# A change to a kernel

A Trainium2 kernel in raw Bass. Each change is traced through the code before it is run; then its result is given, and at the end why.

## The inputs

From the reference program:

~~~python
D_MODEL = 1024
BATCH = 1
SEQ = 512
DEPTH = 1
GRID_W = 64
CTX_LEN = 256
RET_HEADS = 4
RET_DK = 128
RET_DV = 128
RET_CHUNK = 128
WIN_HEADS = 8
WIN_KV_HEADS = 2
WIN_HEAD_DIM = 64
WINDOW = 128
WIN_BLOCK = 128
NA_HEADS = 8
NA_HEAD_DIM = 64
NA_ROWS_MAX = 8
NA_COLS = 16
N_EXPERTS = 16
EXPERT_HIDDEN = 1024
CAPACITY_FACTOR = 2
N_BRANCHES = 3
N_MOD = 6
ROPE_BASE = 10000.0
EPS = 1e-6
NEG_INF = -1e30
RET_QK = RET_HEADS * RET_DK
RET_V = RET_HEADS * RET_DV
WIN_Q = WIN_HEADS * WIN_HEAD_DIM
WIN_KV = WIN_KV_HEADS * WIN_HEAD_DIM
NA_W = NA_HEADS * NA_HEAD_DIM
IN_SPLITS = (('q_r', RET_QK), ('k_r', RET_QK), ('v_r', RET_V), ('g_r', RET_V),
             ('q_w', WIN_Q), ('k_w', WIN_KV), ('v_w', WIN_KV),
             ('q_n', NA_W), ('k_n', NA_W), ('v_n', NA_W),
             ('gates', N_BRANCHES * D_MODEL))
IN_COLS = 2 * RET_QK + 2 * RET_V + WIN_Q + 2 * WIN_KV + 3 * NA_W + N_BRANCHES * D_MODEL
KV_NAMES = ('k_r', 'v_r', 'k_w', 'v_w', 'k_n', 'v_n')
def setup_inputs(seed=0):
    out = dict(first_inputs(seed))
    for name, value in second_inputs(seed + 1).items():
        if name != "x":
            out[name + "_2"] = value
    return out
def setup_inputs(seed=0):
    import zlib
    import numpy as np
    out = dict(_drawn_inputs(seed))
    spreads = {}
    factors = {'b_mod': 2.985,
     'g_mix': 7.649,
     'g_ffn': 7.759,
     'ret_gn': 8.0,
     'win_sink': 8.0,
     'na_rpb': 8.0,
     'mla_q_norm_2': 8.0,
     'mla_kv_norm_2': 6.026,
     'gla_af_b_2': 5.416,
     'gla_ab_b_2': 5.725,
     'pool_scale_2': 4.481,
     'gla_af_w2_2': 3.973,
     'gla_ab_w2_2': 3.941,
     'gla_norm_2': 4.794}
    for name, (base, spread) in spreads.items():
        noise = np.random.default_rng([zlib.crc32(name.encode()), seed]).standard_normal(out[name].shape)
        drawn = base * np.exp(spread * noise) if base else spread * noise
        out[name] = jnp.asarray(drawn.astype(out[name].dtype))
    for name, factor in factors.items():
        out[name] = (out[name] * factor).astype(out[name].dtype)
    return out
~~~

## The kernel

This version passes the check below. Parts that the changes do not touch are left out, as marked.

~~~python
import concourse.bass as bass
from concourse import mybir
from contextlib import ExitStack
import numpy as np
P = 128
D = 1024
KT = D // P
CTX, SEQ = 256, 512
TOK = CTX + SEQ
TT = TOK // P
EPS = 1e-6
NE, CAP, FF = 16, 64, 1024
# ... lines 13 to 18 left out
IMG = ((CTX, SEQ),)
# ... lines 20 to 31 left out
    def cols(w, lead, name, c0, n):
        return [((name, t), w, lead, None, np.arange(c0 + t * P, c0 + t * P + P)) for t in range(n)]
# ... lines 34 to 169 left out
def program(nc, dram, scratch, out):
# ... lines 171 to 176 left out
    with ExitStack() as ctx:
# ... lines 178 to 196 left out
        def sem(name):
            if name not in sems:
                sems[name] = ctx.enter_context(nc.semaphore(name))
            return sems[name]
        psum_free = [sem(f"psum_free{i}") for i in range(3)]
        loaded = [sem(f"weights_loaded{i}") for i in range(NSLOT)]
        psum_full = sem("psum_full")
        group_no = {}
        def cols(*name):
            g = group_no[name]
            return psum[:, (g % 3) * 1024:(g % 3) * 1024 + 1024]
# ... lines 208 to 213 left out
        def area(at, n):
            assert at + n <= ARENA, (at, n, ARENA)
            return arena[:, at:at + n]
        def split(ap, **kw):
            (k, v), = kw.items()
            return ap.rearrange(f"p ({k} n) -> p {k} n", **kw)
        def bank_view(ps, chunks):
            if chunks is ALL:
                return split(ps, a=2)[:, :, 0:384]
            return ps[:, 0:SEQ]
# ... lines 224 to 254 left out
        class Eng:
            def __init__(self, e, name):
                self.e, self.name, self.seen, self.it, self.per = e, name, {}, None, {}
                self.made, self.last = {}, None
            def at(self, value, key):
                return value if self.it is None else self.it * self.per.get(key, 0) + value
            def next(self, name, n=1):
                self.seen[name] = self.seen.get(name, 0) + n
                return sem(name), self.at(self.seen[name], name)
            def upto(self, name, total):
                self.seen[name] = max(total, self.seen.get(name, 0))
                return sem(name), self.at(total, name)
            def sig(self, name, n=1):
                self.made[name] = self.made.get(name, 0) + n
                self.last = (sem(name), self.made[name], name)
                return sem(name), n
            def read(self, *name):
                g = group_no[name]
                self.last = (psum_free[g % 3], g // 3 + 1, "slot")
                return psum_free[g % 3], 1
            def own(self):
                s, v, key = self.last
                return s, self.at(v, key)
            def written(self, *name):
                return psum_full, self.at(group_no[name] + 1, "groups")
# ... lines 280 to 282 left out
            def begin(self, it, per):
                self.it, self.per, self.start = it, per, (dict(self.seen), dict(self.made))
            def end(self, turns):
                seen, made = self.start
# ... lines 287 to 290 left out
                for k, v in list(self.made.items()):
                    self.made[k] = v + (turns - 1) * (v - made.get(k, 0))
                self.it = None
        block = ctx.enter_context(nc.Block())
        YA, YB, YC = (area(i * 2048, 2048) for i in range(3))
# ... lines 296 to 305 left out
        rSq = split(area(RET + 15104, 2048), a=4)
        rRs = split(area(RET + 15104 + 2048, 2048), a=4)
        A3 = split(YA, a=4)
        WIN = 6144
        wQ = split(area(WIN, 2048), a=4)
        wK, wV = area(WIN + 2048, TOK), split(area(WIN + 2816, TOK), a=TT)
# ... lines 312 to 323 stand in the diff
        mMG = split(area(MRG + 8 * TOK, KT * TOK), a=KT)
        mHi = split(arena_parts[:, MRG:MRG + KT * TOK], a=KT)
        mLo = split(arena_parts[:, MRG + 8 * TOK:MRG + (8 + KT) * TOK], a=KT)
        mOUT = split(area(0, KT * TOK), a=KT)
        modRow = {"mod1": area(0, 6 * D), ("mod2", 0): area(MRG, 3 * D), ("mod2", 1): area(MRG, 3 * D)}
        nSq = split(area(ARENA - 4 * TOK, 3 * TOK), a=3)
# ... lines 330 to 382 left out
        def units(qts):
            return [(t, hh, qi) for t in range(4) for hh in range(2) for qi in range(len(qts))]
        ATT = {n: range(2) if n[0] == "mlac" else range(4) for n in PASSES}
        unit_base = {n: sum(8 * len(ATT[m]) for m in PASSES[:i]) for i, n in enumerate(PASSES)}
        def spans(name, qi):
            if name == "win":
                lo, hi = max(qi - 1, 0), min(qi + 1, 3)
# ... lines 390 to 392 left out
            return SEQ, [2, 3, 4, 5, 0, 1]
        @block.tensor
        def _(pe):
# ... lines 396 to 408 left out
            def refill(ins):
                if state["owed"]:
                    ins.then_inc(sem("weights_used"), state["owed"])
# ... lines 412 to 437 left out
            def weight_parts(*name):
# ... lines 439 to 441 left out
                pe.wait_ge(sem("tile_split"), i + 1)
# ... lines 443 to 458 left out
            def project_tokens(tiles, name):
                ps = [group(*name, p) for p in range(TT // 2)]
                for i, tile in enumerate(tiles):
# ... lines 462 to 473 left out
                    if i < len(tiles) - 1:
                        ins.then_inc(sem("token_tile_used"), 1)
                        state["token"] += 1
                        split_reader.append((sem("token_tile_used"), state["token"]))
# ... lines 478 to 503 left out
            def statistics(name, nk, chunks, sq, slots=3):
                ps = group("stat", name)
                for k in range(nk):
# ... lines 507 to 510 left out
                    if k < nk - 1:
                        ins.then_inc(sem("squares_used"), 1)
# ... lines 513 to 518 left out
            def attention(name, score, value, pw):
# ... lines 520 to 535 left out
                def outputs(i):
                    pe.wait_ge(*E.taken("T", name, i))
                    t, hh, qi = us[i]
                    o = psum[:, (6 + t % 2) * 512 + qi * P + hh * 64:(6 + t % 2) * 512 + qi * P + hh * 64 + 64]
                    _, tiles = spans(name, qi)
                    for b, kt in enumerate(tiles):
                        ins = mm(o, pT[:, i % 2, b * P:(b + 1) * P], value(t, hh, kt), b == 0,
                                 b == len(tiles) - 1)
                    ins.then_inc(sem("outputs_done"), 1)
                def back(t):
                    pe.wait_ge(*E.next("outputs_scaled"))
                    ps = group("O", name, t)
                    for qi in range(nq):
                        ins = flip(ps[:, qi * P:(qi + 1) * P], pO_[:, t % 2, qi * P:(qi + 1) * P])
# ... lines 550 to 578 left out
            for t in range(4):
                project_tile(("q_r", t), ("q_r", t), IMG, first=t == 0)
# ... lines 581 to 589 left out
            for t in range(4):
                project_tile(("g_r", t), ("g_r", t), IMG)
            pe.wait_ge(*E.next("rotated", 8))
# ... lines 593 to 602 left out
            def ret_values(h):
                ps = group("rY", h)
                for pr in range(3):
                    pe.wait_ge(*E.taken("rS", h, pr))
                    n = 3 * h + pr
                    for i in range(2):
                        kt = 2 * pr + i
                        ins = mm(ps[:, 0:SEQ], rV[:, kt, h * P:(h + 1) * P], rP[:, n % 4, i * 512:(i + 1) * 512],
# ... lines 611 to 615 left out
            for kind in ("mean", "var"):
                for h in range(4):
# ... lines 618 to 624 left out
                    ins = mm(ps[:, 0:SEQ], C("ones"), src, True, True)
                    ins.then_inc(psum_full, 1)
            for t in range(4):
                project_tile(("q_w", t), ("q_w", t), IMG)
# ... lines 629 to 636 left out
            ins.then_inc(psum_full, 1)
            split_reader.append((psum_full, state["g"]))
            done()
            for t in range(4):
                pe.wait_ge(*E.taken("q_w", t))
            rotations(("q_w",), C("rot_w"), lambda t: wQ[:, t, :], range(4))
# ... lines 643 to 653 stand in the diff
                    r.append((ps[:, 512 - L:512 - L + P], C("ident"), C("wleft"), False, qi == 3))
                if qi < 3:
                    r.append((ps[:, 512 - P:512], C("ident"), C("wright"), False, True))
                r.append((ps[:, 512:768], q, k[:, 0:CTX], True, True))
                return r
            attention("win", win_score, lambda t, hh, kt: wV[:, kt, hh * 64:hh * 64 + 64], attn_area(AT1))
            for t in range(4):
                project_tile(("q_n", t), ("q_n", t), IMG)
            for t in range(4):
                project_tile(("k_n", t), ("k_n", t), ALL)
            project_tokens([("v_n", i) for i in range(4)], ("v_n",))
            for t in range(4):
                pe.wait_ge(*E.taken("q_n", t))
                pe.wait_ge(*E.taken("k_n", t))
# ... lines 668 to 676 stand in the diff
                        (ps[:, 512:768], q, k[:, 0:CTX], True, True)]
            attention("na", na_score,
                      lambda t, hh, kt: nV[:, kt, (2 * t + hh) * 64:(2 * t + hh) * 64 + 64], attn_area(AT2))
            for n in ("win", "na"):
                pe.wait_ge(*E.taken("O", n, 3))
            pe.wait_ge(*E.next("retention_ready", 4))
            merge(0, IMG, [split(Y, a=4) for Y in (YA, YB, YC)], (), src0=CTX)
            w_out(0, lambda f: ("w_out", f), IMG)
            statistics("ffn", KT, IMG, nSq)
# ... lines 686 to 742 left out
            def pair(tag, named, j, following):
                g = state["g"] - 1
                def combine_step(e, k):
                    if e:
# ... lines 747 to 750 left out
                        mm(psum[:, (6 + f % 2) * 512:(7 + f % 2) * 512], eYE[:, f * P:(f + 1) * P],
                           arena[:, bass.ds(j * SEQ + (XP + 4096 - SEQ), SEQ)], True, True)\
                            .then_inc(sem("combine_product"), 1)
# ... lines 754 to 810 left out
            for l in LAYERS:
# ... lines 812 to 889 left out
                for t in range(2):
# ... lines 891 to 896 left out
                    if t == 0:
                        ins.then_inc(sem("squares_used"), 1)
# ... lines 899 to 922 left out
                pe.wait_ge(*E.next("rotated", 8))
# ... lines 924 to 957 left out
        def _(act):
# ... lines 959 to 973 left out
            def high():
                i = E.made.get("high_written", 0)
                n = split_tiles[i]
                act.wait_ge(loaded[n // 2 % NSLOT], 16 * (n // 2 // NSLOT + 1))
                if i >= 2:
                    act.wait_ge(*split_reader[i - 2])
                at = (n // 2 % NSLOT) * UNIT + (n % 2) * 1024
                act_(parts[:, i % 2, 0, :], ring[:, at:at + 1024], ACT.Copy).then_inc(*E.sig("high_written"))
# ... lines 982 to 986 left out
            def shift_in(mod, col, chunks, parted=True):
                for k in range(KT):
# ... lines 989 to 997 left out
                    act_(Hhi[:, k, :], H3[:, k, :], ACT.Copy).then_inc(*E.sig("hidden_high"))
            def evac(name, dst, chunks=None, n=None, func=ACT.Copy, rows=(0, P), ahead=False, **kw):
                if ahead:
                    high()
                act.wait_ge(*E.written(*name))
                ps = cols(*name)[rows[0]:rows[1], :]
                src = ps[:, 0:n] if chunks is None else bank_view(ps, chunks)
                act_(dst, src, func, **kw).then_inc(*E.read(*name))
            def attention(name, pw, sink=False, before=None):
# ... lines 1007 to 1009 left out
                def exps(i):
                    t, hh, qi = us[i]
                    L, _ = spans(name, qi)
                    col = (t % 2) * 8 + qi * 2 + hh
                    act.wait_ge(*E.next("negmax_ready"))
                    if sink:
                        h = t + 4 * hh
# ... lines 1017 to 1024 left out
                    act_(pP[:, i % 2, 0:L + CTX], ps[:, 512 - L:768], ACT.Exp,
                                bias=negmax[:, col:col + 1], accum_out=sums[:, col:col + 1]).then_inc(*E.read("S", name, i))
                exps(0)
                for i in range(len(us)):
                    if i + 1 < len(us):
                        exps(i + 1)
                    if i % 2:
# ... lines 1032 to 1036 left out
                        act_(pT[:, i % 2, 0:n], ps[:, 0:n], ACT.Copy).then_inc(*E.read("T", name, i))
            def gates(key, chunks):
                base = E.seen.get("merged_ready", 0)
                for f in range(0, KT, 2):
                    if f:
                        act.wait_ge(*E.upto("merged_ready", base + f))
                    for b in range(3):
                        for g in (f, f + 1):
                            high()
                            evac(("gate", key, b, g), tok_view(mSG[:, 2 * b + g % 2, :], chunks),
# ... lines 1047 to 1049 left out
                for k in range(KT):
                    act_(mHi[:, k, v], mMG[:, k, v], ACT.Copy).then_inc(*E.sig("merged_high"))
# ... lines 1052 to 1056 left out
            act_(lt2, lt1, ACT.Exp, scale=-1.0).then_inc(*E.sig("act_step"))
# ... lines 1058 to 1061 left out
            high()
            high()
            root(nRs)
            shift_in(modA, 0, ALL)
            for t in range(4):
                evac(("q_r", t), rQ[:, t, :], IMG, ahead=True)
            for t in range(4):
                evac(("k_r", t), tok_view(rK[:, t, :], ALL), ALL, ahead=True)
            token_evac(("v_r",), rV)
            for t in range(4):
                evac(("g_r", t), rSG[:, t, :], IMG, func=ACT.Silu, ahead=True)
            for h in range(4):
                act.wait_ge(*E.next("exponent_ready"))
                e = rE if h % 2 == 0 else YC[:, 0:DW]
                act_(e, e, ACT.Exp).then_inc(*E.sig("decay_ready"))
                if h:
                    evac(("rY", h - 1), A3[:, h - 1, :], n=512)
            evac(("rY", 3), A3[:, 3, :], n=512)
# ... lines 1080 to 1086 left out
            act_(tick[:, 0:1], C("eps"), ACT.Copy).then_inc(*E.sig("act_stage_done"))
            for t in range(4):
                evac(("q_w", t), wQ[:, t, :], IMG, scale=0.125, ahead=True)
            evac(("k_w",), tok_view(wK, ALL), ALL, ahead=True)
            evac(("v_w",), wV.rearrange("p a n -> p (a n)"), n=TOK, ahead=True)
            act.wait_ge(*E.next("dve_stage_done"))
            act.wait_ge(*E.next("pool_stage_done"))
            attention("win", attn_area(AT1), sink=True)
# ... lines 1095 to 1101 stand in the diff
            act.wait_ge(*E.next("dve_stage_done"))
            act.wait_ge(*E.next("pool_stage_done"))
            attention("na", attn_area(AT2))
            act.wait_ge(*E.own())
            act_(tick[:, 0:1], C("eps"), ACT.Copy).then_inc(*E.sig("act_stage_done"))
            act.wait_ge(*E.next("dve_stage_done"))
            act.wait_ge(*E.next("pool_stage_done"))
            gates(0, IMG)
            for f in range(KT - 2):
                high()
# ... lines 1112 to 1114 left out
            shift_in(modA, 24, IMG, parted=False)
            act.wait_ge(*E.own())
            act_(tick[:, 0:1], C("eps"), ACT.Copy).then_inc(*E.sig("act_stage_done"))
            act.wait_ge(*E.next("dve_stage_done"))
            act.wait_ge(*E.next("pool_stage_done"))
            for tt in (0, 2):
                evac(("HT", tt), eHT[:, tt, :], n=1024)
# ... lines 1122 to 1127 left out
            ins.then_inc(*E.read("router"))
            for q in (0, 2):
                evac(("PG", q), ePG[:, 2 * q:2 * q + 2, :].rearrange("p a n -> p (a n)"), n=1024)
            def pair(tag):
                evac((tag, "exp_gate"), eSG, n=1024, func=ACT.Silu)
                evac((tag, "HF", 0), eHF[:, 0:4, :].rearrange("p a n -> p (a n)"), n=512)
                evac((tag, "exp_down"), eYE, n=1024)
# ... lines 1135 to 1141 left out
            for l in LAYERS:
                own = ALL if l == 0 else IMG
# ... lines 1144 to 1150 left out
                high()
                high()
# ... lines 1153 to 1155 left out
                for t in range(2):
                    evac(("gq", l, t), tok_view(gQ[:, t, :], own), own, scale=0.125, ahead=True)
                for t in range(2):
                    evac(("gk", l, t), tok_view(gK[:, t, :], ALL), ALL, ahead=True)
                token_evac(("gv", l), gV)
                evac(("small", l), tok_view(gSM, ALL), ALL, ahead=True)
# ... lines 1162 to 1170 left out
                act_(flat, flat, ACT.Exp, scale=-1.0).then_inc(*E.sig("act_step"))
# ... lines 1172 to 1175 left out
                act_(expT.rearrange("p (a b) -> p a b", b=1), last, ACT.Exp, scale=1.0 / 16)\
                    .then_inc(*E.sig("chunk_decay_ready"))
                for t in range(2):
                    evac(("mq", l, t), tok_view(mRaw[:, t, :], own), own, ahead=True)
                act.wait_ge(*E.next("key_exponents"))
                act_(flat, flat, ACT.Exp, scale=1.0 / 16).then_inc(*E.sig("key_decays"))
                for d in range(2):
                    for cp in range(3):
                        at = d * 1536 + cp * 512
                        evac(("KT", l, d, cp), gKT[:, at:at + 512], n=512)
                def chunk_exps(c):
                    QI, QS, KS, _ = gChunk(c % 2)
                    act.wait_ge(*E.next("chunk_exponents"))
                    act_(QS, QS, ACT.Exp, scale=1.0 / 16)
                    ks = KS.rearrange("p d t s n -> p (d t s n)")
                    act_(ks, ks, ACT.Exp, scale=1.0 / 16)
                    act_(QI, gB[:, :, c * P:(c + 1) * P], ACT.Exp, scale=1.0 / 16)\
                        .then_inc(*E.sig("chunk_decays"))
                chunk_exps(OWN_CHUNKS[l][0])
                for c in OWN_CHUNKS[l]:
# ... lines 1196 to 1201 left out
                    act_(y, src, ACT.Copy).then_inc(*E.read("Y", l, c))
# ... lines 1203 to 1214 left out
                act_(tick[:, 0:1], C("eps"), ACT.Copy).then_inc(*E.sig("act_stage_done"))
                act.wait_ge(*E.next("dve_stage_done"))
                act.wait_ge(*E.next("pool_stage_done"))
                act_(mKR[64:96, :], gSM[64:96, :], ACT.Copy).then_inc(*E.sig("rope_key_ready"))
# ... lines 1219 to 1238 left out
                act_(tick[:, 0:1], C("eps"), ACT.Copy).then_inc(*E.sig("act_stage_done"))
# ... lines 1240 to 1248 left out
                for g in range(4):
# ... lines 1250 to 1255 left out
                    if l == 0:
                        act_(pX[:, x0 + 8:x0 + 8 + CTX], ps[:, 0:CTX], ACT.Copy)
                        act_(pX[:, x0 + 280:x0 + 408], ps[:, CTX:384], ACT.Copy)
                        act_(pX[:, x0 + 408:x0 + 792], ps[:, 512:896], ACT.Copy).then_inc(*E.read("px", l, g))
                    else:
                        act_(pX[:, x0 + 280:x0 + 792], ps[:, 0:SEQ], ACT.Copy).then_inc(*E.read("px", l, g))
# ... lines 1262 to 1270 left out
        def _(dve):
# ... lines 1272 to 1274 left out
            def inverse_std(name, rs, width, chunks, n, mark="var_ready"):
# ... lines 1276 to 1279 left out
                ins.then_inc(*E.read("stat", name))
# ... lines 1281 to 1284 left out
                V.reciprocal(r, r).then_inc(*E.sig("dve_step"))
# ... lines 1286 to 1302 left out
            def rope(name, x, cos, sin, tmp, mark=True):
# ... lines 1304 to 1307 left out
                tt_(tmp, ps[p0:p1, 0:SEQ], sin, ALU.mult).then_inc(*E.read("rot", *name))
                tt_(x, x, cos, ALU.mult).then_inc(*E.sig("dve_step"))
# ... lines 1310 to 1312 left out
                if mark:
                    ins.then_inc(*E.sig("rotated"))
                else:
                    ins.then_inc(*E.sig("dve_step"))
                    dve.wait_ge(*E.own())
            def attention(name, pw, y, col0, sink=False):
# ... lines 1319 to 1321 left out
                def maxes(i):
                    t, hh, qi = us[i]
# ... lines 1324 to 1329 left out
                    if sink:
                        ins.then_inc(*E.sig("dve_step"))
# ... lines 1332 to 1335 left out
                def scale_outputs(t):
# ... lines 1337 to 1339 left out
                    if sink:
                        tt_(r, sums[:, c0:c0 + n], esink[:, c0:c0 + n], ALU.add).then_inc(*E.sig("dve_step"))
                        dve.wait_ge(*E.own())
                        V.reciprocal(r, r).then_inc(*E.sig("dve_step"))
                        dve.wait_ge(*E.own())
                    else:
                        V.reciprocal(r, sums[:, c0:c0 + n]).then_inc(*E.sig("dve_step"))
# ... lines 1347 to 1354 left out
                def collect(t):
                    dve.wait_ge(*E.written("O", name, t))
                    ps = cols("O", name, t)
                    V.tensor_copy(y[:, t, col0:col0 + nq * P], ps[:, 0:nq * P]).then_inc(*E.read("O", name, t))
                maxes(0)
                for i in range(len(us)):
                    if i + 1 < len(us):
                        maxes(i + 1)
                    if i % 2 == 0:
# ... lines 1364 to 1368 left out
                        V.tensor_copy(pT[:, i % 2, 0:n], ps[:, 0:n]).then_inc(*E.read("T", name, i))
# ... lines 1370 to 1375 left out
            def merge(key, chunks):
                for f in range(0, KT, 2):
                    for b in range(3):
                        for g in (f, f + 1):
# ... lines 1380 to 1385 left out
                            tt_(to, tok_view(mSG[:, 2 * b + g % 2, :], chunks),
                                       bank_view(ps, chunks), ALU.mult).then_inc(*E.read("branch", key, b, g))
                            dve.wait_ge(*E.taken("branch", key, b, g))
                            if b:
                                ins = tt_(o, o, to, ALU.add)
                                if b == 1:
                                    ins.then_inc(*E.sig("dve_step"))
# ... lines 1393 to 1399 left out
            def modulation(name, mod, bias, gm, gain):
                for b in range(mod.shape[1] // 8):
# ... lines 1402 to 1404 left out
                    V.tensor_copy(modRow[name][64:66, b * 512:(b + 1) * 512], ps[64:66, 512:1024])\
                        .then_inc(*E.read(name, "row", b))
# ... lines 1407 to 1411 left out
                tt_(by_half(mod.rearrange("p a b -> p (a b)")), src, by_half(Pm(bias)), ALU.add)\
                    .then_inc(*E.read(name))
                dve.wait_ge(*E.taken(name))
                stt(gm, mod[:, 8:16, :], 1.0, split(Pm(gain), a=KT), ALU.add, ALU.mult).then_inc(*E.sig("dve_step"))
# ... lines 1416 to 1420 left out
            ts_(lt2, Pm("decay"), 0.0, None, ALU.min).then_inc(*E.sig("dve_step"))
            dve.wait_ge(*E.own())
            tt_(lg, lt2, lt1, ALU.subtract).then_inc(*E.sig("dve_step"))
            dve.wait_ge(*E.own())
            ts_(lg[:, 4:8], lg[:, 4:8], -1.0, None, ALU.mult).then_inc(*E.sig("dve_step"))
            dve.wait_ge(*E.own())
            modulation("mod1", modA, "bmod", gmA, "gmix")
            stt(gmF.rearrange("p (a b) -> p a b", b=1), modA[:, 32:40, 0:1], 1.0,
                       Pm("gffn").rearrange("p (a b) -> p a b", b=1), ALU.add, ALU.mult).then_inc(*E.sig("dve_step"))
# ... lines 1430 to 1438 left out
            def exponents(h):
                e = rE if h % 2 == 0 else YC[:, 0:DW]
# ... lines 1441 to 1443 left out
                ts_(e, rDist, 0.0, lg[:, h:h + 1], ALU.max, ALU.mult).then_inc(*E.sig("dve_step"))
# ... lines 1445 to 1447 left out
            for h in range(4):
# ... lines 1449 to 1451 left out
                e = rE if h % 2 == 0 else YC[:, 0:DW]
# ... lines 1453 to 1456 left out
                ins.then_inc(*E.sig("dve_step"))
                dve.wait_ge(*E.own())
                for pr in range(3):
# ... lines 1460 to 1469 left out
                    ins.then_inc(*E.read("rS", h, pr))
            for h in range(4):
                dve.wait_ge(*E.written("rmean", h))
                ps = cols("rmean", h)
                stt(A3[:, h, :], ps[:, 0:512], -1.0 / P, A3[:, h, :], ALU.mult, ALU.add).then_inc(*E.read("rmean", h))
            dve.wait_ge(*E.own())
            for h in range(4):
                dve.wait_ge(*E.written("rvar", h))
                ps = cols("rvar", h)
                ts_(rRs[:, h, :], ps[:, 0:512], 1.0 / P, EPS, ALU.mult, ALU.add).then_inc(*E.read("rvar", h))
            for h in range(4):
                dve.wait_ge(*E.next("std_ready"))
                V.reciprocal(rRs[:, h, :], rRs[:, h, :]).then_inc(*E.sig("dve_step"))
                dve.wait_ge(*E.own())
                stt(A3[:, h, :], A3[:, h, :], Pm("retgn")[:, h:h + 1], rRs[:, h, :], ALU.mult, ALU.mult).then_inc(*E.sig("dve_step"))
                dve.wait_ge(*E.own())
                dve.wait_ge(*E.taken("g_r", h))
                tt_(A3[:, h, :], A3[:, h, :], rSG[:, h, :], ALU.mult).then_inc(*E.sig("retention_ready"))
            dve.wait_ge(*E.own())
            V.memset(tick[:, 1:2], 0.0).then_inc(*E.sig("dve_stage_done"))
            dve.wait_ge(*E.next("act_stage_done"))
            dve.wait_ge(*E.next("pool_stage_done"))
            dve.wait_ge(*E.next("win_tables_loaded", 16))
# ... lines 1493 to 1498 stand in the diff
            dve.wait_ge(*E.next("act_stage_done"))
            dve.wait_ge(*E.next("pool_stage_done"))
            attention("na", attn_area(AT2), split(YC, a=4), 0)
            dve.wait_ge(*E.own())
            V.memset(tick[:, 1:2], 0.0).then_inc(*E.sig("dve_stage_done"))
            dve.wait_ge(*E.next("act_stage_done"))
            dve.wait_ge(*E.next("pool_stage_done"))
            merge(0, IMG)
            dve.wait_ge(*E.next("residual_reloaded", 16))
            for f in range(KT):
                dve.wait_ge(*E.written("out", 0, f))
                ps = cols("out", 0, f)
                stt(R3[:, f, CTX:TOK], ps[:, 0:SEQ], modA[:, 16 + f, 0:1], R3[:, f, CTX:TOK],
                           ALU.mult, ALU.add).then_inc(*E.read("out", 0, f))
                dve.wait_ge(*E.taken("out", 0, f))
                V.tensor_copy(tick[:, 4:5], R3[:, f, TOK - 1:TOK]).then_inc(*E.sig("residual_ready"))
            inverse_std("ffn", nRs, SEQ, IMG, D)
            scale_in(lambda k, c: gmF[:, k:k + 1], IMG)
# ... lines 1517 to 1520 left out
            for tt in (1, 3):
                dve.wait_ge(*E.written("HT", tt))
                ps = cols("HT", tt)
                V.tensor_copy(eHT[:, tt, :], ps[:, 0:1024]).then_inc(*E.read("HT", tt))
# ... lines 1525 to 1528 left out
            V.reciprocal(r16, s16).then_inc(*E.sig("dve_step"))
# ... lines 1530 to 1534 left out
            V.tensor_copy(eW[0:NE, 0, :], ps[0:NE, 0:512]).then_inc(*E.read("affT"))
            dve.wait_ge(*E.taken("affT"))
            for n in range(CAP // 8):
                a, b = eW[0:NE, n % 2, :], eW[0:NE, (n + 1) % 2, :]
                V.max(top8[0:NE, :], a).then_inc(*E.sig("dve_step"))
                dve.wait_ge(*E.own())
                V.match_replace(b, top8[0:NE, :], a, -1.0).then_inc(*E.sig("dve_step"))
                dve.wait_ge(*E.own())
            ts_(eM[0:NE, :], eW[0:NE, (CAP // 8) % 2, :], 0.0, None, ALU.is_lt).then_inc(*E.sig("dve_step"))
            dve.wait_ge(*E.own())
            V.memset(eA[0:NE, :], 1.0).then_inc(*E.sig("dve_step"))
            dve.wait_ge(*E.own())
            V.tensor_tensor_scan(eC[0:NE, :], eA[0:NE, :], eM[0:NE, :], 0.0, ALU.mult, ALU.add).then_inc(*E.sig("dve_step"))
            dve.wait_ge(*E.own())
            tt_(eC[0:NE, :], eC[0:NE, :], eM[0:NE, :], ALU.mult).then_inc(*E.sig("dve_step"))
# ... lines 1550 to 1553 left out
            V.tensor_copy(posn, split(ps[:, 0:4 * NE], a=4)).then_inc(*E.read("pos"))
            dve.wait_ge(*E.taken("pos"))
            slots = C("slots").unsqueeze(1).to_broadcast([P, NE, CAP])
            for tt in range(4):
                p3 = split(eP[:, tt, :], a=NE)
                tt_(p3, slots, posn[:, tt, :].unsqueeze(2).to_broadcast([P, NE, CAP]), ALU.is_equal).then_inc(*E.sig("dve_step"))
# ... lines 1560 to 1562 left out
            for q in (1, 3):
                dve.wait_ge(*E.written("PG", q))
                ps = cols("PG", q)
                V.tensor_copy(ePG[:, 2 * q:2 * q + 2, :].rearrange("p a n -> p (a n)"),
                                     ps[:, 0:1024]).then_inc(*E.read("PG", q))
            def tokens(*name):
                dve.wait_ge(*E.written(*name))
                ps = cols(*name)
                V.tensor_copy(eXE.rearrange("p a n -> p (a n)"), ps).then_inc(*E.read(*name))
# ... lines 1572 to 1574 left out
            for n in [k for k in group_no if k[0] == "pad"]:
# ... lines 1576 to 1578 left out
                V.tensor_copy(tick[:, 6:7], ps[:, 0:1]).then_inc(*E.read(*n))
            def pair(tag, following):
# ... lines 1581 to 1588 left out
                tt_(eHID[:, 512:1024], eSG[:, 512:1024], ps[:, 512:1024], ALU.mult)\
                    .then_inc(*E.read(tag, "exp_up"))
# ... lines 1591 to 1594 left out
                V.tensor_copy(eHF[:, 4:8, :].rearrange("p a n -> p (a n)"), ps[:, 0:512])\
                    .then_inc(*E.read(tag, "HF", 1))
# ... lines 1597 to 1601 left out
            dve.wait_ge(*E.upto("combined", E.made["combined"]))
            for q in range(4):
                dve.wait_ge(*E.written("comb", q))
                ps = cols("comb", q)
                for i in range(2):
# ... lines 1607 to 1611 left out
                    else:
                        ins.then_inc(*E.read("comb", q))
# ... lines 1614 to 1619 left out
            for l in LAYERS:
# ... lines 1621 to 1624 left out
                tt_(pgB, modB[:, 16:24, :], split(Pm("post" + L), a=KT), ALU.mult).then_inc(*E.sig("dve_step"))
# ... lines 1626 to 1633 left out
                for d in range(2):
                    for t in range(2):
# ... lines 1636 to 1639 left out
                        ts_(tok_view(gLM[:, 2 * d + t, :], ALL), bank_view(ps, ALL), bias, 0.0,
                                   ALU.add, ALU.min).then_inc(*E.read("decay", l, d, t))
# ... lines 1642 to 1644 left out
                tt_(flat(gLM), flat(gLM), flat(gT1), ALU.subtract).then_inc(*E.sig("dve_step"))
# ... lines 1646 to 1657 left out
                tt_(gTc[:, 12:24, :], end(12, 24, P - 1), gBc[:, 12:24, :], ALU.subtract).then_inc(*E.sig("dve_step"))
                dve.wait_ge(*E.own())
                tt_(flat(gB[:, 2:4, :]), flat(gT1[:, 2:4, :]), flat(gLM[:, 2:4, :]), ALU.add).then_inc(*E.sig("dve_step"))
# ... lines 1661 to 1669 left out
                for d, order in enumerate(SCAN):
                    for n, c in enumerate(order[:-1]):
# ... lines 1672 to 1681 left out
                        ins.then_inc(*E.read("U", l, d, c))
                        dve.wait_ge(*E.taken("U", l, d, c))
                def chunk_exponents(c):
# ... lines 1685 to 1695 left out
                    ins.then_inc(*E.sig("dve_step"))
# ... lines 1697 to 1716 left out
                for i in range(2):
                    V.memset(gChunk(i)[3].rearrange("p a s b n -> p (a s b n)"), 0.0).then_inc(*E.sig("dve_step"))
                dve.wait_ge(*E.taken("gq", l, 1))
                chunk_exponents(OWN_CHUNKS[l][0])
                for c in OWN_CHUNKS[l]:
# ... lines 1722 to 1735 left out
                    ins.then_inc(*E.read("A", l, c))
                    dve.wait_ge(*E.taken("A", l, c))
                    tt_(gAT, gAT, back, ALU.add).then_inc(*E.sig("chunk_weights"))
                for h in range(4):
                    dve.wait_ge(*E.written("stat", ("gla", l, h)))
                    ps = cols("stat", ("gla", l, h))
                    ts_(tok_view(gRs[:, h, :], own), bank_view(ps, own), 1.0 / P, EPS,
                               ALU.mult, ALU.add).then_inc(*E.read("stat", ("gla", l, h)))
                for h in range(4):
                    dve.wait_ge(*E.next("std_ready"))
                    r, y = view(gRs[:, h, :]), view(YG[:, h, :])
                    V.reciprocal(r, r).then_inc(*E.sig("dve_step"))
                    dve.wait_ge(*E.own())
                    stt(y, y, Pm("glan" + L), r, ALU.mult, ALU.mult).then_inc(*E.sig("dve_step"))
# ... lines 1750 to 1767 left out
                for h in range(8):
                    dve.wait_ge(*E.written("uk", l, h))
                    ps = cols("uk", l, h)
                    V.tensor_copy(tok_view(mK[0:64, h, :], ALL), bank_view(ps[0:64, :], ALL)).then_inc(*E.read("uk", l, h))
# ... lines 1772 to 1790 left out
                for g in range(4):
# ... lines 1792 to 1795 left out
                    stt(y, bank_view(ps, own), Pm("pscale" + L)[:, g:g + 1], y, ALU.mult, ALU.mult).then_inc(*E.read("mixed", l, g))
# ... lines 1797 to 1807 left out
        def _(pool):
            E = Eng(pool, "pool")
            G_ = nc.gpsimd
            pool.dma_start(par[:, :], dram["params"]).then_inc(sem("params_loaded"), 16)
            pool.dma_start(con[:, :], dram["consts"]).then_inc(sem("consts_loaded"), 16)
            pool.dma_start(R3, dram["acts"]).then_inc(sem("residual_loaded"), 16)
            pool.dma_start(rTab, dram["t_ret"]).then_inc(sem("ret_tables_loaded"), 16)
            def low(n=1):
                for _ in range(n):
                    i = E.made.get("tile_split", 0)
                    t = split_tiles[i]
                    pool.wait_ge(*E.next("high_written"))
                    at = (t // 2 % NSLOT) * UNIT + (t % 2) * 1024
                    G_.tensor_tensor(parts[:, i % 2, 1, :], ring[:, at:at + 1024], parts[:, i % 2, 0, :],
                                     ALU.subtract).then_inc(*E.sig("tile_split"))
            low(22)
            G_.memset(tick[:, 2:3], 0.0).then_inc(*E.sig("pool_stage_done"))
# ... lines 1825 to 1830 stand in the diff
                for half in range(2):
                    src = bass.AP(dram["rpb"].tensor, (h * 15 + 1 - half) * 127, [[1, 64], [127, 14], [1, 64]])
                    pool.dma_start(nB[64 * half:64 * half + 64, h, :].rearrange("p (a c) -> p a c", a=14), src)\
                        .then_inc(sem("bias_loaded"), 16)
            pool.wait_ge(*E.next("mask_loaded", 16))
            pool.wait_ge(*E.next("bias_loaded", 16 * 16))
            for h in range(8):
                b = nB[:, h, :].rearrange("p (a c) -> p a c", a=14)
                G_.tensor_tensor(b, b, nMask.unsqueeze(1).to_broadcast([P, 14, 64]), ALU.add)\
                    .then_inc(*E.sig("bias_ready"))
            pool.wait_ge(*E.own())
# ... lines 1842 to 1847 stand in the diff
            pool.wait_ge(*E.next("act_stage_done"))
            pool.wait_ge(*E.next("dve_stage_done"))
            low(24)
            pool.wait_ge(*E.written("gate", 0, 2, KT - 1))
            pool.dma_start(R3[:, :, CTX:TOK], dram["acts"][:, :, CTX:TOK]).then_inc(sem("residual_reloaded"), 16)
            pool.dma_start(R3[:, :, 0:CTX], dram["ctx2"]).then_inc(sem("ctx2_loaded"), 16)
            low(6)
            pool.wait_ge(*E.own())
            G_.memset(tick[:, 2:3], 0.0).then_inc(*E.sig("pool_stage_done"))
            pool.wait_ge(*E.next("act_stage_done"))
            pool.wait_ge(*E.next("dve_stage_done"))
            pool.dma_start(eWR, dram["router"]).then_inc(sem("router_loaded"), 16)
            for l in LAYERS:
# ... lines 1861 to 1865 left out
                pool.dma_start(scratch, R3).then_inc(sem("residual_saved"), 16)
                low(17)
                pool.wait_ge(*E.own())
                G_.memset(tick[:, 2:3], 0.0).then_inc(*E.sig("pool_stage_done"))
                pool.wait_ge(*E.next("act_stage_done"))
                pool.wait_ge(*E.next("dve_stage_done"))
                pool.dma_start(area(MW, 1024), dram["t_mla"]).then_inc(sem("mla_tables_loaded"), 16)
                low(1)
                pool.wait_ge(*E.own())
                G_.memset(tick[:, 2:3], 0.0).then_inc(*E.sig("pool_stage_done"))
                pool.wait_ge(*E.next("act_stage_done"))
                pool.wait_ge(*E.next("dve_stage_done"))
                pool.dma_start(pCnt, dram["t_count"]).then_inc(sem("counts_loaded"), 16)
                for b in range(2):
                    for c0, n in ((0, 8), (264, 16), (792, 8)):
                        ins = G_.memset(pX[:, b * (TOK + 32) + c0:b * (TOK + 32) + c0 + n], 0.0)
                if l == 1:
                    for b in range(2):
                        ins = G_.memset(pX[:, b * (TOK + 32) + 8:b * (TOK + 32) + 264], 0.0)
# ... lines 1885 to 1888 left out
                for g in range(4):
# ... lines 1890 to 1894 left out
                    for n in range(g + 1):
# ... lines 1896 to 1899 left out
                        G_.tensor_tensor(o[:, new:w - new], a[:, new - s1:w - new - s1],
                                                a[:, new + s2:w - new + s2], ALU.add).then_inc(*E.sig("pool_step"))
                        pool.wait_ge(*E.own())
                        a, lo = o, new
                    segs = ([(8, 0, CTX)] if l == 0 else []) + [(280, CTX, SEQ)]
                    for x0, c0, n in segs:
                        ins = G_.tensor_tensor(pO[:, g, c0:c0 + n], a[:, x0:x0 + n], pCnt[:, g, c0:c0 + n],
                                               ALU.mult)
                    ins.then_inc(*E.sig("pool_step"))
                    pool.wait_ge(*E.own())
                    for x0, c0, n in segs:
                        ins = G_.tensor_tensor(pO[:, g, c0:c0 + n], pO[:, g, c0:c0 + n], u[:, x0:x0 + n],
# ... lines 1912 to 1917 left out
                pool.dma_start(R3, scratch).then_inc(sem("residual_reloaded"), 16)
                low(6)
                pool.wait_ge(sem("residual_reloaded"), 16 * (l + 2))
                for k in range(KT):
                    pool.wait_ge(*E.next("update_ready"))
                    v = slice(0, TOK) if l == 0 else slice(CTX, TOK)
                    G_.tensor_tensor(R3[:, k, v], R3[:, k, v], mOUT[:, k, v], ALU.add)\
                        .then_inc(*E.sig("residual_updated"))
        @block.sync
        def _(sp):
# ... lines 1928 to 1930 left out
            with sp.Fori(1, rounds) as it:
                for s in range(NSLOT):
                    sp.wait_ge(sem("weights_used"), it * NSLOT + (s + 1 - NSLOT))
                    sp.dma_start(ring[:, s * UNIT:(s + 1) * UNIT], dram["weights"][it * NSLOT + s, :, :])\
                        .then_inc(loaded[s], 16)
            for k in range(KT):
                sp.wait_ge(sem("residual_updated"), KT + k + 1)
                sp.dma_start(out[:, k, :], R3[:, k, CTX:TOK]).then_inc(sem("output_written"), 16)
            sp.wait_ge(sem("output_written"), 16 * KT)
# ... lines 1940 to 1946 left out
    for i, (name, w, lead, rows, cols) in enumerate(plan):
# ... lines 1948 to 1967 left out
    both = lambda a, b: np.stack([col(a), col(b)], 2).reshape(P, -1)
# ... lines 1969 to 2008 left out
~~~

## The check

Each version is built for the chip and then run in the instruction-level simulator with its race detector on. The run must end, and the outputs must be finite and agree with the reference within bounds. A version can fail by a data race, a semaphore race, a deadlock, NaN or inf, wrong values, a read of memory that it has not written, or a refusal by the build. The simulator fills memory that was never written with NaN and refuses most reads of bytes that still belong to an earlier tile. The race detector takes semaphore waits and drains, with what follows from them, as order. Queue order serves between TensorE's matmuls and transposes, except in the row-tile case below; on another engine it does not order a compute instruction's write after an earlier compute instruction's read, whatever the distance. It also counts as data races, when nothing orders them, two engines on one PSUM bank and 32-partition quadrant, reads included; two matmuls from different row tiles of one tiling mode into one bank and quadrant; and two Pool instructions in which different Q7 cores both read or both write the same 16 partitions, the cores being counted from each operand's start partition. A wait on an engine's compute instruction covers its earlier compute instructions. Most reads of SBUF or PSUM bytes last written under another tensor's name are refused, padding included.

## Change 1, to the kernel above

~~~diff
--- before.py
+++ after.py
@@ -312,12 +312,14 @@
         wCos, wSin = area(WIN + 3584, 512), area(WIN + 4096, 512)
         wTmp = area(WIN + 4608, 1024)
         AT1 = WIN + 5632
+        wKb = area(WIN + 9728, TOK)
         NA = 6144
         nQ, nK = split(area(NA, 2048), a=4), split(area(NA + 2048, 3072), a=4)
         nV = split(area(NA + 5120, 3072), a=TT)
         AT2 = NA + 8192
         nB = split(area(NA + 12288, 7168), h=8)
         nMask = area(NA + 19456, 64)
+        nQb = split(YC, a=4)
         MRG = 9216
         mSG = split(area(MRG, 6 * TOK), a=6)
         mTmp = split(area(MRG + 6 * TOK, 2 * TOK), a=2)
@@ -643,11 +645,13 @@
             pe.wait_ge(*E.taken("k_w"))
             rotations(("k_w",), C("rot_w"), lambda t: wK[:, CTX:TOK], range(1))
             pe.wait_ge(*E.next("rotated", 5))
+            pe.wait_ge(*E.next("window_keys_padded"))
+            pe.wait_ge(*E.next("second_keys_padded"))
             pe.wait_ge(*E.taken("v_w"))
             def win_score(ps, t, hh, qi):
                 L, tiles = spans("win", qi)
-                q = wQ[hh * 64:hh * 64 + 64, t, qi * P:(qi + 1) * P]
-                k = wK[hh * 64:hh * 64 + 64, :]
+                q = wQ[:, t, qi * P:(qi + 1) * P]
+                k = (wK, wKb)[hh]
                 lo = tiles[0] * P
                 r = [(ps[:, 512 - L:512], q, k[:, lo:lo + L], True, False)]
                 if qi > 0:
@@ -668,9 +672,10 @@
             for p in range(TT // 2):
                 pe.wait_ge(*E.taken("v_n", p))
             pe.wait_ge(*E.next("bias_ready", 8))
+            pe.wait_ge(*E.next("queries_padded"))
             def na_score(ps, t, hh, qi):
-                q = nQ[hh * 64:hh * 64 + 64, t, qi * P:(qi + 1) * P]
-                k = nK[hh * 64:hh * 64 + 64, t, :]
+                q = (nQ, nQb)[hh][:, t, qi * P:(qi + 1) * P]
+                k = nK[:, t, :]
                 a0 = 6 - 2 * qi
                 return [(ps[:, 0:512], q, k[:, CTX:TOK], True, False),
                         (ps[:, 0:512], C("flip"), nB[:, 2 * t + hh, a0 * 64:(a0 + 8) * 64], False, True),
@@ -1095,7 +1100,11 @@
             act.wait_ge(*E.own())
             act_(tick[:, 0:1], C("eps"), ACT.Copy).then_inc(*E.sig("act_stage_done"))
             for t in range(4):
-                evac(("q_n", t), nQ[:, t, :], IMG, scale=0.125, ahead=True)
+                high()
+                act.wait_ge(*E.written("q_n", t))
+                ps = cols("q_n", t)
+                act_(nQ[0:64, t, :], ps[0:64, 0:SEQ], ACT.Copy, scale=0.125)
+                act_(nQb[64:128, t, :], ps[64:128, 0:SEQ], ACT.Copy, scale=0.125).then_inc(*E.read("q_n", t))
             for t in range(4):
                 evac(("k_n", t), tok_view(nK[:, t, :], ALL), ALL, ahead=True)
             token_evac(("v_n",), nV)
@@ -1493,6 +1502,10 @@
             for t in range(4):
                 rope(("q_w", t), wQ[:, t, :], wCos, wSin, wTmp[:, 0:512])
             rope(("k_w", 0), wK[:, CTX:TOK], wCos, wSin, wTmp[:, 0:512])
+            dve.wait_ge(sem("rotated"), E.made["rotated"])
+            V.tensor_copy(wKb[64:128, :], wK[64:128, :]).then_inc(*E.sig("dve_step"))
+            dve.wait_ge(*E.own())
+            V.memset(wK[64:128, :], 0.0).then_inc(*E.sig("window_keys_padded"))
             attention("win", attn_area(AT1), split(YB, a=4), 0, sink=True)
             dve.wait_ge(*E.own())
             V.memset(tick[:, 1:2], 0.0).then_inc(*E.sig("dve_stage_done"))
@@ -1825,6 +1838,9 @@
             pool.wait_ge(*E.next("act_stage_done"))
             pool.wait_ge(*E.next("dve_stage_done"))
             pool.dma_start(area(WIN + 3584, 1024), dram["t_win"]).then_inc(sem("win_tables_loaded"), 16)
+            pool.wait_ge(*E.own())
+            G_.memset(wKb[0:64, :], 0.0).then_inc(*E.sig("second_keys_padded"))
+            pool.wait_ge(*E.own())
             low(2)
             pool.dma_start(nMask, dram["t_colmask"]).then_inc(sem("mask_loaded"), 16)
             for h in range(8):
@@ -1842,6 +1858,11 @@
             G_.memset(tick[:, 2:3], 0.0).then_inc(*E.sig("pool_stage_done"))
             pool.wait_ge(*E.next("act_stage_done"))
             pool.wait_ge(*E.next("dve_stage_done"))
+            pool.wait_ge(*E.own())
+            G_.memset(nQ[64:128, :, :], 0.0).then_inc(*E.sig("pool_step"))
+            pool.wait_ge(*E.own())
+            G_.memset(nQb[0:64, :, :], 0.0).then_inc(*E.sig("queries_padded"))
+            pool.wait_ge(*E.own())
             low(12)
             pool.wait_ge(*E.own())
             G_.memset(tick[:, 2:3], 0.0).then_inc(*E.sig("pool_stage_done"))
~~~

### Trace

1. Hunks in order.
 - Layout: `wKb = area(WIN + 9728, TOK)` is arena columns 15872 to 16640. `nQb = split(YC, a=4)` is columns 4096 to 6144.
 - PE, window: two new waits, `window_keys_padded` and `second_keys_padded`; q and k now span 128 partitions, with k chosen from `(wK, wKb)[hh]`.
 - PE, na: wait `queries_padded`; q comes from `(nQ, nQb)[hh]`, k is all of `nK[:, t, :]`.
 - ACT: `evac(("q_n", t), ...)` becomes `high()`, a wait, and two half-partition copies.
 - DVE: copy of wK's upper half into wKb, then a zero of wK's upper half.
 - Pool, window: zero of `wKb[0:64]`.
 - Pool, na: zeros of `nQ[64:128]` and `nQb[0:64]`.

2. Does wKb land on a live window buffer? wQ is 6144 to 8192, wK 8192 to 8960, wV 8960 to 9728, wCos and wSin 9728 to 10752, wTmp 10752 to 11776, AT1 starts at 11776. AT2 = 14336 and nB = 18432 leave 4096 columns for an attention area, so AT1 ends at 15872, exactly where wKb begins. nB, filled by Pool DMA during the window stage, begins at 18432 and wKb ends at 16640. `area` asserts against ARENA, and nMask already reaches 25664. The placement is disjoint.

3. Could retention data still occupy wKb when it is written? Pool's memset follows its waits for `act_stage_done` and `dve_stage_done`, first values. DVE sends the latter after its last `retention_ready` and an own wait; the variance matmuls were awaited through `written("rvar", h)`. DVE's own write of `wKb[64:128]` follows its waits for the ACT and Pool stages. Both writers therefore come after retention's users. The hidden tensor's address is in left-out lines, but nB and AT2 are filled while later gate projections still need that tensor, so it cannot lie in those columns.

4. The DVE sequence. `wait_ge(sem("rotated"), E.made["rotated"])` covers the final rope of k_w. Columns 0 to 255 of wK came from ACT's k_w evacuation; PE waited `taken("k_w")` before the rotation, and `rope` consumes that rotation's PSUM group, so the order carries to DVE. The copy signals `dve_step`, `E.own()` waits for it, and only then does the memset overwrite `wK[64:128]`. PE's earlier read of wK in the rotation is closed by that same PSUM wait. The next wK reads, the scores, wait for `window_keys_padded` >= 1, signalled once by the memset.

5. Values in the window. For hh = 0, q holds both heads and wK holds kv head 0 below and zeros above, so the 128-row contraction gives head 0's product. For hh = 1, wKb has zeros in 0:64 from Pool and the old upper keys in 64:128. All 768 columns are written in both halves. wQ is finite in both halves. The product equals the former one over 64 rows. The mask matmuls add to the same columns with unchanged start flags.

6. Pool core rule, window. The memset on `wKb[0:64]` starts at partition 0, and `E.own()` stands before and after it. The prior compute is the awaited `tick` memset; `low(2)` comes after. A DMA between them is not a compute instruction. `second_keys_padded` reaches 1 once and PE asks for 1.

7. Does that memset starve PE? The projections up to v_w need 4 + 4 + 4 + 4 + 4 + 1 + 1 = 22 split tiles, which `low(22)` supplied beforehand. The memset waits only for stage signals sent without the window scores: ACT's and DVE's first stage marks come before their window waits. No cycle forms.

8. nQ and nQb writers. ACT writes `nQ[0:64, t]` from PSUM rows 0:64 and `nQb[64:128, t]` from rows 64:128, 512 columns each, starts 0 and 64. Only the second increments via `E.read("q_n", t)`; a wait on it covers the first. Each t has one `high()` as before, so tile order and counts stay. ScalarE can read PSUM and write SBUF.

9. ACT writes YC before it waits for DVE's second stage mark: does DVE still use YC? The window's output is `split(YB, a=4)`. YC last served as `YC[:, 0:DW]` for odd retention heads, and ACT waited for the first `dve_stage_done` before window attention. nQ overlays wQ; ACT's last window exponent waited for the last score group, after which PE no longer reads wQ. Both destinations are free.

10. Pool's na memsets. They follow the second `act_stage_done` and `dve_stage_done`. They touch `nQ[64:128]` and `nQb[0:64]`, while ACT touches the complementary halves, so concurrency is harmless. Core check: a memset starting at partition 64 maps cores differently from one at 0; `E.own()` separates the tick memset from the first, the first from the second, and the second from `low(12)`. These operands are SBUF, legal for GpSimd. PE waits for `queries_padded` >= 1; that signal also covers the first memset, already awaited. None of them needs a later projection, so `low(12)` still proceeds.

11. The riskiest overlap: na attention writes its result into the same YC that holds nQb. `collect(t)` writes `y[:, t, 0:512]`, over `nQb[:, t, :]`. For t = 0, DVE waits `written("O", "na", 0)`. PE issues `back(0)` after the outputs of all eight units of t = 0, and those outputs depend on the exponents of the corresponding scores, so every score reading row 0 precedes it. Scores of t = 1 use row 1, columns 4608 to 5120, untouched by `collect(0)`. A middle row, t = 2, behaves alike; at t = 3 the last scores precede the last O group. The exact lookahead is in left-out lines, but it can only prefetch rows above t.

12. Values in na. hh = 0: nQ has upper zeros, so nK's upper head drops out. hh = 1: nQb has lower zeros. nK is fully written and finite. PE's waits for `taken("q_n", t)` and `taken("k_n", t)` remain.

13. AT2 covers wKb's columns. DVE and ACT enter na attention only after the stage marks that follow all window scores, so this reuse is ordered. Three added semaphores are small against the 256 on the core, of which some are reserved, though the total is not printed.

14. Weighing: no fault followed. The riskiest new access is `collect(t)` over `nQb[:, t, :]`, closed by `dve.wait_ge(*E.written("O", name, t))` and the row separation. The remaining doubt lies in left-out helpers and addresses. The forecast is that the version passes.

Verdict before the run: it passes the check (chance of passing: 88 in 100).

### Result

The version passed the check. It also gave the right result on a Trainium2 chip.

## Why change 1 passed

A near version failed with a data race:

~~~text
RaceCondition: Serialization hazard (Pool instruction with Q7 core 4 writing SBUF partitions 64-79 then Pool instruction with Q7 core 0 writing SBUF partitions 64-79): the earlier instruction is Pool instruction #62 and engine Pool is only synchronized with Pool instructions through #61 when the current instruction issues; two Q7 cores both reading, or both writing, the same 16 SBUF partitions at the same time can corrupt data and hang the Pool engine (seen on trn2 hardware). Make the Pool engine wait for the earlier instruction's completion before it issues the current one.
Earlier instruction:
[cut]
~~~

From that version to this one:

~~~diff
--- before.py
+++ after.py
@@ -1839,5 +1839,7 @@
             pool.wait_ge(*E.next("dve_stage_done"))
             pool.dma_start(area(WIN + 3584, 1024), dram["t_win"]).then_inc(sem("win_tables_loaded"), 16)
+            pool.wait_ge(*E.own())
             G_.memset(wKb[0:64, :], 0.0).then_inc(*E.sig("second_keys_padded"))
+            pool.wait_ge(*E.own())
             low(2)
             pool.dma_start(nMask, dram["t_colmask"]).then_inc(sem("mask_loaded"), 16)
@@ -1857,6 +1859,9 @@
             pool.wait_ge(*E.next("act_stage_done"))
             pool.wait_ge(*E.next("dve_stage_done"))
-            G_.memset(nQ[64:128, :, :], 0.0)
+            pool.wait_ge(*E.own())
+            G_.memset(nQ[64:128, :, :], 0.0).then_inc(*E.sig("pool_step"))
+            pool.wait_ge(*E.own())
             G_.memset(nQb[0:64, :, :], 0.0).then_inc(*E.sig("queries_padded"))
+            pool.wait_ge(*E.own())
             low(12)
             pool.wait_ge(*E.own())
~~~

The easiest place to break is Pool's `G_.memset(nQ[64:128, :, :], 0.0)`. Its operand starts at partition 64, so Q7 core 0 writes partitions 64 to 79. In a Pool operand that starts at 0 and spans 128 partitions, core 4 writes them.

The message states the rule: two cores must not write the same 16 partitions at once, and Pool must wait for the earlier instruction before issuing the later one. The Trainium skill's GPSIMD page says likewise that consecutive Pool instructions are no barrier between cores.

The near version had no own wait before this memset. Its message has core 4 first and core 0 second, with Pool synchronized only through #61. The pair is likely the start-0 `G_.memset(tick[:, 2:3], 0.0)` and the nQ memset. The waits between them were for ACT and DVE stages, which left that last Pool memset uncovered.

Here `pool.wait_ge(*E.own())` stands first and waits for the `pool_stage_done` increment of that tick memset. The nQ memset now signals `pool_step` and is awaited too, so the start-0 tile subtractions of `low(12)` cannot meet its cores. The near run shows only the first pair; the later one was not run.

The other overlay holds: `collect(t)` overwrites only row t of nQb, after `dve.wait_ge(*E.written("O", name, t))`.

The trace in hindsight. The forecast was right. Step 10 decided it: it names the different core map at start 64 and places an own wait on both sides of the nQ memset. The recount agrees: 22 tiles, AT1 ending at 15872, wKb to 16640, nMask to 25664. Step 11 rested partly on the left-out body between scores, outputs and `back`, and step 3 inferred the hidden tensor's place. The result settles both for the simulator's check, as well as the total of semaphores left open in step 13.

To carry over. When a Pool compute instruction is added with an operand that starts at a nonzero partition, map its Q7 cores from that start and check that Pool itself waits for its neighbours with another start, before and after; waits on other engines' stage signals did not cover Pool's own last instruction here.
